# A change to a kernel

A Trainium2 kernel in Tile. Each change is traced through the code before it is run; then its result is given, and at the end why.

## The inputs

From the reference program:

~~~python
D_MODEL = 1024
BATCH = 1
SEQ = 1024
DEPTH = 2
GRID_W = 64
Q_BLOCK = 128
EPS = 1e-6
MIN_FORGET = 1e-20
A_HEADS = 6
A_KV_HEADS = 2
A_GROUP = A_HEADS // A_KV_HEADS
A_HEAD_DIM = 64
A_AXIS_DIM = A_HEAD_DIM // 2
ROPE_THETA = 10000.0
A_WIDTH = A_HEADS * A_HEAD_DIM
A_KV_WIDTH = A_KV_HEADS * A_HEAD_DIM
B_HEADS = 4
B_HEAD_DIM = 48
B_V_DIM = 2 * B_HEAD_DIM
B_QK_WIDTH = B_HEADS * 2 * B_HEAD_DIM
B_WIDTH = B_HEADS * B_V_DIM
C_HEADS = 4
C_KEY_DIM = 64
C_VAL_DIM = 64
C_KEY_WIDTH = C_HEADS * C_KEY_DIM
C_VAL_WIDTH = C_HEADS * C_VAL_DIM
C_CHUNK = 16
D_MIX = A_WIDTH + B_WIDTH + C_VAL_WIDTH
IN_SPLITS = (A_WIDTH, A_KV_WIDTH, A_KV_WIDTH,
             B_QK_WIDTH, B_QK_WIDTH, B_WIDTH,
             C_KEY_WIDTH, C_KEY_WIDTH, C_KEY_WIDTH, C_VAL_WIDTH, C_VAL_WIDTH)
IN_COLS = A_WIDTH + 2 * A_KV_WIDTH + 2 * B_QK_WIDTH + B_WIDTH + 3 * C_KEY_WIDTH + 2 * C_VAL_WIDTH
D_FF = 2816
CONV_W = 3
kernel_name = 'hymba_style_bidir_hybrid_trunk'
def setup_inputs(seed: int = 0) -> dict:
    key = jax.random.key(seed)
    ks = jax.random.split(key, 17)
    f32 = jnp.float32
    def nrm(k, shape, scale):
        return jax.random.normal(k, shape, f32) * scale
    def gain(k, shape):
        return 1.0 + 0.02 * jax.random.normal(k, shape, f32)
    return {
        'x': nrm(ks[0], (BATCH, SEQ, D_MODEL), 1.0),
        'attn_norm': gain(ks[1], (DEPTH, D_MODEL)),
        'w_in': nrm(ks[2], (DEPTH, D_MODEL, IN_COLS), D_MODEL ** -0.5),
        'a_q_norm': gain(ks[3], (DEPTH, A_HEAD_DIM)),
        'a_k_norm': gain(ks[4], (DEPTH, A_HEAD_DIM)),
        'b_q_norm': gain(ks[5], (DEPTH, B_HEAD_DIM)),
        'b_k_norm': gain(ks[6], (DEPTH, B_HEAD_DIM)),
        'b_lambda': nrm(ks[7], (DEPTH, 4, B_HEAD_DIM), 0.1),
        'b_sub_norm': gain(ks[8], (DEPTH, B_WIDTH)),
        'c_lb_logits': nrm(ks[9], (DEPTH, C_KEY_WIDTH), 0.5),
        'c_out_norm': gain(ks[10], (DEPTH, C_VAL_WIDTH)),
        'w_out': nrm(ks[11], (DEPTH, D_MIX, D_MODEL), D_MIX ** -0.5),
        'ffn_norm': gain(ks[12], (DEPTH, D_MODEL)),
        'w_up': nrm(ks[13], (DEPTH, D_MODEL, 2 * D_FF), D_MODEL ** -0.5),
        'conv_w': nrm(ks[14], (DEPTH, CONV_W, D_FF), CONV_W ** -0.5),
        'conv_b': nrm(ks[15], (DEPTH, D_FF), 0.02),
        'w_down': nrm(ks[16], (DEPTH, D_FF, D_MODEL), D_FF ** -0.5),
    }
def setup_inputs(seed=0):
    import zlib
    import numpy as np
    out = dict(_drawn_inputs(seed))
    spreads = {}
    factors = {'a_q_norm': 8.0,
     'a_k_norm': 8.0,
     'b_q_norm': 4.756,
     'b_k_norm': 4.95,
     'b_lambda': 2.768,
     'b_sub_norm': 4.349,
     'c_lb_logits': 3.367,
     'c_out_norm': 6.844,
     'ffn_norm': 2.848,
     'conv_b': 3.957}
    for name, (base, spread) in spreads.items():
        noise = np.random.default_rng([zlib.crc32(name.encode()), seed]).standard_normal(out[name].shape)
        drawn = base * np.exp(spread * noise) if base else spread * noise
        out[name] = __import__('jax').numpy.asarray(drawn.astype(out[name].dtype))
    for name, factor in factors.items():
        out[name] = (out[name] * factor).astype(out[name].dtype)
    return out
~~~

## The kernel

This version passes the check below. Parts that the changes do not touch are left out, as marked.

~~~python
import math
from contextlib import ExitStack
import concourse.bass as bass
import concourse.tile as tile
from concourse import mybir
from concourse._compat import with_exitstack
F32 = mybir.dt.float32
F32R = mybir.dt.float32r
F16 = mybir.dt.float16
U8 = mybir.dt.uint8
AF = mybir.ActivationFunctionType
ALU = mybir.AluOpType
AX = mybir.AxisListType.X
P = 128
D = 1024
T = 1024
KC = D // P
NT = T // P
DEPTH = 2
EPS = 1e-6
MIN_FORGET = 1e-20
D_FF = 2816
NFF = D_FF // P
NGRP = NFF // 2
LEVELS = (1, 2, 4, 8, 16, 32, 64)
A_H, A_KV, A_D = 6, 2, 64
B_H, B_D, B_V = 4, 48, 96
CIN = 256
PP_GA, PP_GF, PP_LB, PP_SUB = 0, 16, 32, 36
PP_CW, PP_CB, PP_N = 44, 44 + 2 * NFF * 3, 44 + 2 * NFF * 4
BR_GQ, BR_GK, BR_BQ, BR_BK, BR_CG, BR_LAM, BR_N = 0, 64, 128, 176, 224, 480, 672
OUT_ORDER = (0, 4, 1, 5, 2, 6, 3, 7)
NSLOT = 13
NR = 8
NX = 16
NWEIGHT = 10
NHALF = 2
ORDER = "b00 b01 b10 b11 b20 b21 b30 b31 a00 a01 a10 a11 a20 a21 a30 a31 a40 a41 a50 a51"
AHEAD = 4
RATIO = (3, 2)
def run_beside(main, beside, last):
    for _ in main:
        for b in list(beside):
            b[2] += b[1]
            while b[2] >= 1.0:
                b[2] -= 1.0
                if next(b[0], False) is False:
                    beside.remove(b)
                    break
    for g, _, _ in beside:
        if g is not last:
            for _ in g:
                pass
class Trunk:
    def __init__(self, ctx, tc, ins, out):
        self.tc, self.nc, self.i, self.out = tc, tc.nc, ins, out
        nc = tc.nc
        self.cp = ctx.enter_context(tc.tile_pool(name="const", bufs=1))
        self.u = ctx.enter_context(tc.tile_pool(name="u", bufs=NSLOT))
        self.x = ctx.enter_context(tc.tile_pool(name="x", bufs=NX))
        self.r8 = ctx.enter_context(tc.tile_pool(name="r8", bufs=NR))
        self.h = ctx.enter_context(tc.tile_pool(name="h", bufs=NHALF))
        self.w = ctx.enter_context(tc.tile_pool(name="w", bufs=NWEIGHT))
        self.sm = ctx.enter_context(tc.tile_pool(name="sm", bufs=4))
        self.lp = ctx.enter_context(tc.tile_pool(name="lp", bufs=1))
        self.dr = ctx.enter_context(tc.tile_pool(name="dr", bufs=1, space=bass.MemoryType.DRAM))
        self.ps2 = ctx.enter_context(tc.tile_pool(name="ps2", bufs=2, space=bass.MemoryType.PSUM))
        self.ps1 = ctx.enter_context(tc.tile_pool(name="ps1", bufs=2, space=bass.MemoryType.PSUM))
        self.n = 0
        def const(name, shape, dt=F32):
            t = self.cp.tile(shape, dt, name=name, tag=name)
            return t
# ... lines 73 to 87 left out
        self.mask = const("mask", [P, 2, len(LEVELS), 64], U8)
        self.late_consts = False
        self.lbp = const("lbp", [P, DEPTH, 4])
        self.rope = const("rope", [P, 2, NT, 32])
        self.fa = const("fa", [P, 2, 4])
        nc.vector.memset(self.fa, A_D**-0.5)
        nc.vector.memset(self.fa[:, 1, 2:4], 1.0)
        self.fb = const("fb", [P, 2, 8])
        nc.vector.memset(self.fb, 1.0)
        for h in range(B_H):
            slope = 2.0 ** (-8.0 * (h + 1) / B_H)
            nc.vector.memset(self.fb[:, h // 2, 4 * (h % 2) : 4 * (h % 2) + 2], B_D**-0.5 / slope)
    def slot(self, shape, dt=F32, name="u"):
        self.n += 1
        return self.u.tile(shape, dt, name=f"{name}_{self.n}", tag="u")
    def half(self, shape, name):
        self.n += 1
        return self.h.tile(shape, F32, name=f"{name}_{self.n}", tag="h")
    def xslot(self, shape, dt=F32, name="x"):
        self.n += 1
        return self.x.tile(shape, dt, name=f"{name}_{self.n}", tag="x")
    def rslot(self, shape, dt=F32, name="r"):
        self.n += 1
        return self.r8.tile(shape, dt, name=f"{name}_{self.n}", tag="r")
    def wslot(self, shape, dt=F32, name="w"):
        self.n += 1
        return self.w.tile(shape, dt, name=f"{name}_{self.n}", tag="w")
    def small(self, shape, dt=F32, name="s", bufs=None):
        self.n += 1
        return self.sm.tile(shape, dt, name=f"{name}_{self.n}", tag=name, bufs=bufs)
    def bank2(self, shape, dt=F32):
        self.n += 1
        return self.ps2.tile(shape, dt, name=f"pa_{self.n}", tag="pa")
    def bank1(self, shape, dt=F32, tag="pb"):
        self.n += 1
        return self.ps1.tile(shape, dt, name=f"{tag}_{self.n}", tag=tag)
    def load_late_consts(self):
        nc = self.nc
        m = self.slot([P, 896], name="mtmp")
        nc.sync.dma_start(m, self.i["c_mask"])
        nc.gpsimd.tensor_copy(self.mask.rearrange("p d l t -> p (d l t)"), m)
        for j in range(2):
            w = self.slot([P, 960], name="ttmp")
            nc.sync.dma_start(w, self.i["c_toep"][j])
            nc.gpsimd.tensor_copy(self.toep[:, 960 * j : 960 * j + 960], w)
        nc.sync.dma_start(self.rope, self.i["c_rope"])
    def rsqrt(self, out, ss, n, shape):
        nc = self.nc
        nc.vector.tensor_scalar(out, ss, 1.0 / n, EPS, op0=ALU.mult, op1=ALU.add)
        w = 1
        for s in shape:
            w *= s
        e = self.mhalf[:, :w]
        nc.gpsimd.tensor_tensor(out, out, e, op=ALU.pow)
# ... lines 142 to 181 left out
        ps = self.bank1([P, NT])
# ... lines 183 to 195 left out
    def mm_feature_major(self, ps, wh, wl, xh, xl, ks):
        nc = self.nc
        n = len(ks)
        for j, k in enumerate(ks):
            for w, x, first, last in ((wh(k), xh[k], j == 0, False), (wh(k), xl[k], False, False), (wl(k), xh[k], False, j == n - 1)):
                for hf in range(2):
                    nc.tensor.matmul(ps[:, hf * 512 : hf * 512 + 512], w, x[:, hf * 512 : hf * 512 + 512], start=first, stop=last)
    def mm_token_major(self, ps, t, W, xh, xl, cols):
        nc = self.nc
        ts = slice(t * P, (t + 1) * P)
        kp = KC // len(W)
        for k in range(KC):
            wh, wl = W[k // kp]
            for x, w, first, last in ((xh[k], wh, k == 0, False), (xh[k], wl, False, False), (xl[k], wh, False, k == KC - 1)):
                nc.tensor.matmul(ps, x[:, ts], w[:, k % kp, :cols], start=first, stop=last)
# ... lines 211 to 214 left out
            def group(name, j, cols):
                kp = 4 if cols == 256 else 2
                for m in range(KC // kp):
                    plan.append((i[name][l, j, m], [P, kp, cols]))
            def blocks(name, js):
                for j in js:
                    plan.append((i[name][l, j], [P, KC, P]))
# ... lines 222 to 241 left out
    def down_order(hf):
        return range(NGRP) if hf == 0 else range(NGRP - 1, -1, -1)
    def prefetch(self, n, raw=1):
        nc = self.nc
        stop = len(self.plan) if self.stop is None else self.stop
        want = min(stop, self.given + n + raw)
        while len(self.raws) < want:
            src, shape = self.plan[len(self.raws)]
            w = self.wslot(shape, name="wraw")
            nc.sync.dma_start(w, src)
            self.raws.append(w)
            split = min(stop, self.given + n)
            while len(self.ready) < min(split, len(self.raws)):
                self.split_next()
        while len(self.ready) < min(stop, self.given + n):
            self.split_next()
    def split_next(self):
        nc = self.nc
        j = len(self.ready)
        w, shape = self.raws[j], self.plan[j][1]
        h = self.wslot(shape, F32R, name="wh")
        lo = self.wslot(shape, F32R, name="wl")
        nc.scalar.activation(h, w, AF.Copy)
        nc.vector.tensor_tensor(lo, w, h, op=ALU.subtract)
        self.ready.append((h, lo))
    def take(self, n=1):
        self.prefetch(n, 0)
        got = self.ready[self.given : self.given + n]
        self.given += n
        return got
    def layer_params(self, l):
        nc = self.nc
        br = self.lp.tile([P, BR_N], F32, name=f"br{l}", tag="br")
        nc.sync.dma_start(br, self.i["p_br"][l])
        self.br = br
        self.gb = self.lp.tile([P, B_D], F32, name=f"gb{l}", tag="gb")
        nc.gpsimd.tensor_tensor(self.gb, br[:, BR_BQ : BR_BQ + B_D], br[:, BR_BK : BR_BK + B_D], op=ALU.mult)
    def lam(self, l):
        nc = self.nc
        init = 0.8 - 0.6 * math.exp(-0.3 * l)
        lp = self.br[:, BR_LAM : BR_LAM + 192].rearrange("p (a b d) -> p a b d", a=2, b=2)
        pr = self.small([P, 2, 48], name="lam_p", bufs=1)
        e = self.small([P, 2], name="lam_e", bufs=1)
        nl = self.small([P, 1], name="nlam", bufs=2)
        nc.vector.tensor_tensor(pr, lp[:, :, 0, :], lp[:, :, 1, :], op=ALU.mult)
        nc.vector.tensor_reduce(e, pr, axis=AX, op=ALU.add)
        nc.scalar.activation(e, e, AF.Exp)
        nc.vector.tensor_tensor(nl, e[:, 1:2], e[:, 0:1], op=ALU.subtract)
        nc.vector.tensor_scalar(nl, nl, -init, None, op0=ALU.add)
        sub = self.small([P, B_H], name="gsub", bufs=2)
        nc.vector.tensor_scalar(sub, self.pp[:, PP_SUB + l * B_H : PP_SUB + (l + 1) * B_H], 1.0 - init, None, op0=ALU.mult)
        return nl, sub
    def proj_cvg(self, p, xh, xl, r):
        nc = self.nc
        W = self.take(2)
# ... lines 297 to 315 left out
    def proj_cz(self, l, p, xh, xl, rbc):
        nc = self.nc
        res = []
        for j in range(3):
# ... lines 320 to 325 left out
            if j == 0:
                s = self.slot([P, T], name="csg")
                nc.scalar.activation(s, z, AF.Sigmoid)
                nc.gpsimd.tensor_tensor(z, z, s, op=ALU.mult)
            else:
                nc.scalar.activation(z, z, AF.Sigmoid)
# ... lines 332 to 336 left out
    def proj_a(self, xh, xl, r):
        nc = self.nc
        gq, gk = (self.br[:, o : o + A_D].unsqueeze(1) for o in (BR_GQ, BR_GK))
        for grp in range(2):
            outs = [(self.aq[4 * grp :],)] * (4, 2)[grp] + [(self.akd[k, 0], self.akd[k, 1]) for k in range(2 * grp)]
            W = self.take(2)
            for t4 in range(NT // 4):
                ps = self.bank2([P, 4, 4, A_D])
                sq = self.slot([P, 4, 4, A_D], name="asq")
                q = self.slot([P, 4, 4, A_D], name="aqr")
                for b in range(4):
                    self.mm_token_major(ps[:, b], 4 * t4 + b, W, xh, xl, 256)
                    if b < 3:
                        yield
                rt = [r[:, t : t + 1] for t in range(4 * t4, 4 * t4 + 4)]
                for b in range(4):
                    nc.scalar.activation(sq[:, b], ps[:, b], AF.Square, scale=rt[b])
                for b in range(4):
                    for hs, g in ((slice(0, 4), gq),) if grp == 0 else ((slice(0, 2), gq), (slice(2, 4), gk)):
                        g = g.broadcast_to([P, hs.stop - hs.start, A_D])
                        nc.vector.scalar_tensor_tensor(q[:, b, hs], ps[:, b, hs], rt[b], g, op0=ALU.mult, op1=ALU.mult)
                yield
                ss = self.small([P, 4, 4], name="ass")
                sf = ss.rearrange("p b h -> p (b h)")
                nc.vector.tensor_reduce(ss, sq, axis=AX, op=ALU.add)
                self.rsqrt(sf, sf, A_D, [16])
                nc.vector.tensor_tensor(ss, ss, self.fa[:, grp].unsqueeze(1).broadcast_to([P, 4, 4]), op=ALU.mult)
                nc.vector.tensor_tensor(q, q, ss.unsqueeze(3).broadcast_to([P, 4, 4, A_D]), op=ALU.mult)
                c, s = (self.rope[:, j, 4 * t4 : 4 * t4 + 4].unsqueeze(2).broadcast_to([P, 4, 8, 32]) for j in range(2))
                qv, sv = (x.rearrange("p b h (y d) -> p b (h y) d", y=2) for x in (q, sq))
                nc.gpsimd.tensor_tensor(sv, qv, s, op=ALU.mult)
                nc.vector.tensor_tensor(qv, qv, c, op=ALU.mult)
                nc.vector.tensor_tensor(q[:, :, :, 0:32], q[:, :, :, 0:32], sq[:, :, :, 32:64], op=ALU.subtract)
                nc.vector.tensor_tensor(q[:, :, :, 32:64], q[:, :, :, 32:64], sq[:, :, :, 0:32], op=ALU.add)
                yield from self.turn([(q[:, 2 * j : 2 * j + 2], A_D, outs, 4 * t4 + 2 * j) for j in range(2)])
                self.prefetch(2, 1)
    def proj_b(self, pr, xh, xl, r):
        nc = self.nc
        W = self.take(4)
        for t2 in range(NT // 2):
            ps = self.bank2([P, 2, 512])
            v = ps[:, :, :384].rearrange("p b (s d) -> p b s d", d=B_D)
            sq = self.slot([P, 2, 8, B_D], name="bsq")
            q = self.slot([P, 2, 8, B_D], name="bqk")
            for b in range(2):
                self.mm_token_major(ps[:, b, :384], 2 * t2 + b, W, xh, xl, 384)
                for e in range(2) if b else ():
                    rt = r[:, 2 * t2 + e : 2 * t2 + e + 1]
                    nc.scalar.activation(sq[:, e], v[:, e], AF.Square, scale=rt)
                    nc.scalar.activation(q[:, e], v[:, e], AF.Copy, scale=rt)
                yield
            ss = self.small([P, 2, 8], name="bss")
            nc.vector.tensor_reduce(ss, sq, axis=AX, op=ALU.add)
            self.rsqrt(ss.rearrange("p b h -> p (b h)"), ss.rearrange("p b h -> p (b h)"), B_D, [16])
            nc.vector.tensor_tensor(ss, ss, self.fb[:, pr].unsqueeze(1).broadcast_to([P, 2, 8]), op=ALU.mult)
            nc.vector.tensor_tensor(q, q, ss.unsqueeze(3).broadcast_to([P, 2, 8, B_D]), op=ALU.mult)
            qv = q.rearrange("p b (j s i) d -> p (b j) s i d", j=2, s=2)[:, :, 0]
            g = self.gb.unsqueeze(1).unsqueeze(1).broadcast_to([P, 4, 2, B_D])
            nc.gpsimd.tensor_tensor(qv, qv, g, op=ALU.mult)
            later = []
            for j in range(2):
                h = 2 * pr + j
                outs = [(self.bq[2 * h :],)] * 2 + [(self.bk[h, k, 0], self.bk[h, k, 1]) for k in range(2)]
                later.append((q[:, :, 4 * j : 4 * j + 4], B_D, outs, 2 * t2))
            yield from self.turn(later)
            self.prefetch(t2 + 1, 1)
    def proj_v(self, xh, xl, r):
        nc = self.nc
        self.v = []
        for grp in range(2):
            W = self.take(2)
            vs = [self.rslot([P, 2, 512], F32R, name="v") for _ in range(NT // 2)]
            self.v.append([vs[t // 2][:, t % 2] for t in range(NT)])
            for t4 in range(NT // 4):
                ps = self.bank2([P, 4, 256])
                for b in range(4):
                    self.mm_token_major(ps[:, b], 4 * t4 + b, W, xh, xl, 256)
                    if b < 3:
                        yield
                ev = [(ps[:, b], r[:, 4 * t4 + b : 4 * t4 + b + 1], self.v[grp][4 * t4 + b]) for b in range(4)]
                for src, rt, v in ev:
                    nc.scalar.activation(v[:, 0:256], src, AF.Copy, scale=rt)
                for src, rt, v in ev:
                    nc.vector.scalar_tensor_tensor(v[:, 256:320], src[:, 192:256], rt, v[:, 192:256], op0=ALU.mult, op1=ALU.subtract)
                    nc.vector.scalar_tensor_tensor(v[:, 320:512], src[:, 0:192], rt, v[:, 0:192], op0=ALU.mult, op1=ALU.subtract)
                yield
                if grp == 0:
                    self.prefetch(2, 0)
    def recurrence(self, p, V, G, q, ff, fb):
        nc = self.nc
        F = (ff, fb)
        KX, QP, TT = [], [], []
# ... lines 429 to 432 left out
        ks = self.slot([P, T], name="ksum")
        nc.gpsimd.tensor_tensor(ks, KX[0], KX[1], op=ALU.add)
        QB = []
        for d in range(2):
# ... lines 437 to 441 left out
            for hd in range(2):
                nc.gpsimd.memset(x[64 - hd * 64 : 128 - hd * 64, :, hd, :], 0.0)
            QB.append(x)
            yield
        nc.vector.tensor_tensor(ks, ks, q, op=ALU.mult)
        ps = self.bank1([P, NT, 2])
        for c in range(NT):
            nc.tensor.matmul(ps[:, c, :], ks[:, c * P : (c + 1) * P], self.hsel, start=True, stop=True)
        dv = self.small([P, NT, 2], name="cdv", bufs=2)
        nc.vector.tensor_copy(dv, ps)
        A = []
        for hd in range(2):
            a = self.rslot([P, NT, P], name="ca")
            nc.gpsimd.tensor_tensor(
                a, self.ident.unsqueeze(1).broadcast_to([P, NT, P]), dv[:, :, hd : hd + 1].broadcast_to([P, NT, P]), op=ALU.mult
            )
            A.append(a.rearrange("p c t -> p (c t)"))
            yield
        cur = [F[0], F[1]]
        off = 0
        for li, h in enumerate(LEVELS):
            nb = 64 // h
            nn = T // (2 * h)
            for d in range(2):
                side = 1 - d
                qv = QP[d].rearrange("p (n w h) -> p n w h", w=2, h=h)
                for hf in range(2):
                    x = QB[d][:, hf]
                    for hd in range(2):
                        rows = slice(hd * 64, hd * 64 + 64)
                        nc.scalar.activation(x[rows, hd, :], qv[rows, hf * nn // 2 : (hf + 1) * nn // 2, side, :], AF.Copy)
                    ps = self.bank1([P, 4, 2, nb, h], tag=("pt", "pb")[d])
# ... lines 474 to 491 left out
        KT = []
# ... lines 493 to 502 left out
        SB = []
        for d in range(2):
            S = self.half([P, NT, 64], "cs")
# ... lines 506 to 509 left out
            for c in order:
                for hd in range(2):
                    rows = slice(hd * 64, hd * 64 + 64)
                    nc.tensor.matmul(ps[rows, c, :], KT[d][:, c, rows], V[:, c, rows], start=True, stop=True)
            for j, c in enumerate(order):
                to = c + 1 if d == 0 else c - 1
                if j == 0:
# ... lines 517 to 520 left out
            for hd in range(2):
                rows = slice(hd * 64, hd * 64 + 64)
                nc.scalar.activation(sb[rows, to, hd, :], S[rows, to, :], AF.Copy)
            SB.append(sb)
            yield
        O = self.slot([P, T], name="oc")
        for hf in range(2):
            ps = self.bank1([P, 4, 2, 64])
            for j in range(4):
                c = 4 * hf + j
                cs = slice(c * P, (c + 1) * P)
                nc.tensor.matmul(ps[:, j], QP[0][:, cs], SB[0][:, c], start=True, stop=False)
                for hd in range(2):
                    nc.tensor.matmul(ps[:, j, hd, :], A[hd][:, cs], V[:, c, hd * 64 : hd * 64 + 64], start=False, stop=False)
                nc.tensor.matmul(ps[:, j], QP[1][:, cs], SB[1][:, c], start=False, stop=True)
                if j % 2:
                    yield
# ... lines 538 to 545 left out
            of = o.rearrange("p (c h) v -> p c (h v)", h=2)
            nc.gpsimd.tensor_tensor(of, of, G[:, 4 * hf : 4 * hf + 4, :], op=ALU.mult)
            yield
            pt = self.bank1([P, 4, P])
            for j in range(4):
                nc.tensor.transpose(pt[:, j, :], of[:, j, :], self.ident)
            nc.scalar.activation(O[:, hf * 512 : hf * 512 + 512], pt.rearrange("p c t -> p (c t)"), AF.Copy)
            yield
        self.O[6 + p] = O
    def turn(self, later):
        now, self.later = self.later, later
        for x in now:
            self.stack(*x)
            yield
    def stack(self, src, w, outs, t0):
        nc = self.nc
        st = self.slot([P, 2, 512], F32R, name="st")
        for b in range(2):
            sp = st[:, b, : 8 * w].rearrange("p (j s d) -> p j s d", s=2, d=w)
            nc.scalar.activation(sp[:, :, 0], src[:, b], AF.Copy)
            nc.gpsimd.tensor_tensor(sp[:, :, 1], src[:, b], sp[:, :, 0], op=ALU.subtract)
        for b in range(2):
            ps = self.bank1([P, 4, P], F32R, tag=("pt", "pb")[b])
            for j in range(4):
                nc.tensor.transpose(ps[: 2 * w, j, :], st[:, b, 2 * j * w : 2 * j * w + 2 * w], self.identr)
            o = st[: 2 * w, b].rearrange("p (j t) -> p j t", j=4)
            nc.scalar.activation(o, ps[: 2 * w], AF.Copy)
            o = o.bitcast(F32)
            ts = slice((t0 + b) * P, (t0 + b + 1) * P)
            nq = sum(len(x) == 1 for x in outs)
            nc.sync.dma_start(outs[0][0].rearrange("j f t -> f j t")[:, :nq, ts], o[:, :nq])
            for j, x in enumerate(outs):
                for i, dst in enumerate(x if len(x) > 1 else ()):
                    src_ = o[i * w : i * w + w, j].unsqueeze(1).broadcast_to([w, 2, P])
                    nc.sync.dma_start(dst.rearrange("(s f) t -> f s t", s=2)[:, :, ts], src_)
    def load(self, src, w, slot):
        x = slot([P, T], F32R, name="qk")
        self.nc.gpsimd.dma_start(x[: 2 * w], src)
        return x
    def prep_a(self, h):
        g = h // 3
        if h % 3 == 0:
            self.ak[g] = [self.load(self.akd[g, i], A_D, self.wslot) for i in range(2)]
            yield
        self.heads["a", h] = [(self.load(self.aq[h], A_D, self.slot), self.ak[g])]
        yield
    def prep_b(self, h):
        subs = []
        for i in range(2):
            k = [self.load(self.bk[h, i, j], B_D, self.wslot) for j in range(2)]
            yield
            subs.append((self.load(self.bq[2 * h + i], B_D, self.slot), k))
            yield
        self.heads["b", h] = subs
    def scores(self, q, kk, rows, t):
        nc = self.nc
        ps = self.bank2([P, T])
        for hf in range(2):
            hs = slice(hf * 512, hf * 512 + 512)
            for w in range(2):
                nc.tensor.matmul(ps[:, hs], q[:rows, t * P : (t + 1) * P], kk[w][:rows, hs], start=w == 0, stop=w == 1)
        return ps
    def probs_a(self, h, qh, Pt):
        nc = self.nc
        ((q, kk),) = self.heads["a", h]
        for t in range(4 * qh, 4 * qh + 4):
            ps = self.scores(q, kk, 2 * A_D, t)
            nm = self.small([P, 1], name="nm", bufs=6)
            nc.vector.tensor_reduce(nm, ps, axis=AX, op=ALU.max, negate=True)
            e = self.xslot([P, T], name="pa")
            z = self.small([P, 1], name="z", bufs=6)
            nc.scalar.activation(e, ps, AF.Exp, bias=nm, accum_out=z)
            nc.vector.reciprocal(z, z)
            nc.gpsimd.tensor_scalar(e, e, z, 1.0, op0=ALU.mult, op1=ALU.mult)
            Pt.append(e)
            yield
    def probs_b(self, h, qh, Pt):
        nc = self.nc
        slope = 2.0 ** (-8.0 * (h + 1) / B_H)
        Z = self.small([P, 4], name="Z", bufs=3)
        self.Z = Z
        for t in range(4 * qh, 4 * qh + 4):
            es = []
            z = self.small([P, 2], name="zb", bufs=6)
            for i, (q, kk) in enumerate(self.heads["b", h]):
                ps = self.scores(q, kk, 2 * B_D, t)
                nm = self.small([P, 1], name="nmb", bufs=6)
                e = self.xslot([P, T], name="pb")
                o = 896 - P * t
                nc.vector.tensor_tensor_reduce(
                    e, ps, self.toep[:, o : o + T], scale=-slope, scalar=3.0e38, op0=ALU.add, op1=ALU.min, accum_out=nm
                )
                nc.scalar.activation(e, e, AF.Exp, bias=nm, scale=-1.0, accum_out=z[:, i : i + 1])
                es.append(e)
                yield
            r = self.small([P, 2], name="zr", bufs=6)
            nc.vector.reciprocal(r, z)
            nc.vector.tensor_copy(Z[:, t % 4 : t % 4 + 1], r[:, 0:1])
            nc.vector.scalar_tensor_tensor(r[:, 1:2], z[:, 0:1], self.nlam, r[:, 1:2], op0=ALU.mult, op1=ALU.mult)
            nc.gpsimd.tensor_scalar(es[1], es[1], r[:, 1:2], 1.0, op0=ALU.mult, op1=ALU.mult)
            nc.gpsimd.tensor_tensor(es[0], es[0], es[1], op=ALU.add)
            Pt.append(es[0])
    def weigh(self, Pt, acc, passes):
        nc = self.nc
        for k2 in range(NT // 2):
            hi = self.xslot([P, 2, 512], F32R, name="pth")
            lo = self.xslot([P, 2, 512], F32R, name="ptl")
            for kk in range(2):
                k = 2 * k2 + kk
                ps = self.bank1([P, 512], tag="pt")
                for t in range(4):
                    nc.tensor.transpose(ps[:, t * P : (t + 1) * P], Pt[t][:, k * P : (k + 1) * P], self.ident)
                nc.scalar.activation(hi[:, kk], ps, AF.Copy)
                nc.vector.tensor_tensor(lo[:, kk], ps, hi[:, kk], op=ALU.subtract)
            for kk in range(2):
                k = 2 * k2 + kk
                ops = [(s, (hi, lo)[w][:, kk, :]) for s, w in passes(k)]
                for j, (s, x) in enumerate(ops):
                    nc.tensor.matmul(acc, s, x, start=k == 0 and j == 0, stop=k == NT - 1 and j == len(ops) - 1)
            yield
    def values_a(self, h, qh, Pt):
        nc = self.nc
        g, c = h // 3, h // 2
        if self.O[c] is None:
            self.O[c] = self.slot([P, T], name="oa")
        O = self.O[c]
        acc = self.bank1([P, 512])
        yield from self.weigh(Pt, acc, lambda k: [(self.v[g][k][:, 192:320], w) for w in range(2)])
        me = slice(64 * (h % 2), 64 * (h % 2) + 64)
        ot = slice(64 - 64 * (h % 2), 128 - 64 * (h % 2))
        tmp = self.half([P, 512], "oat")
        nc.scalar.activation(tmp[me, :], acc[ot, :], AF.Copy)
        nc.vector.tensor_tensor(O[me, qh * 512 : qh * 512 + 512], acc[me, :], tmp[me, :], op=ALU.add)
    def values_b(self, h, qh, Pt):
        nc = self.nc
        Z = self.Z
        acc = self.bank1([P, 512])
        av = acc[:B_V, :]
        def passes(kt):
            v, o = self.v[h // 2][kt], h % 2 * B_V
            vh, vl = v[:, o : o + B_V], v[:, 320 + o : 320 + o + B_V]
            return [(vh, 0), (vh, 1), (vl, 0)]
        yield from self.weigh(Pt, av, passes)
        for j in range(3):
            if self.O[3 + j] is None:
                self.O[3 + j] = self.slot([P, T], name="ob")
        o = self.half([P, 512], "obr")
        sq = self.half([P, 512], "obs")
        nc.scalar.activation(o[:B_V, :], av, AF.Copy, scale=self.gsub[:B_V, h : h + 1])
        nc.scalar.activation(sq[:B_V, :], av, AF.Square)
        pr = self.bank1([P, 4])
        for j in range(4):
            nc.tensor.matmul(pr[:, j : j + 1], sq[:B_V, j * P : (j + 1) * P], self.ones[:B_V, 0:1], start=True, stop=True)
        rs = self.small([P, 4], name="obrs")
        zz = self.small([P, 4], name="obzz")
        nc.vector.tensor_tensor(zz, Z, Z, op=ALU.mult)
        nc.vector.tensor_tensor(rs, pr, zz, op=ALU.mult)
        self.rsqrt(rs, rs, B_V, [4])
        nc.vector.tensor_tensor(rs, rs, Z, op=ALU.mult)
        pb = self.bank1([P, 512])
        for j in range(4):
            dg = self.small([P, P], name="dg", bufs=2)
            nc.vector.tensor_scalar(dg, self.ident, rs[:, j : j + 1], None, op0=ALU.mult)
            nc.tensor.matmul(pb[:B_V, j * P : (j + 1) * P], self.ones[:, :B_V], dg, start=True, stop=True)
        qs = slice(qh * 512, qh * 512 + 512)
        if h < 3:
            nc.vector.tensor_tensor(self.O[3 + h][:B_V, qs], o[:B_V, :], pb[:B_V, :], op=ALU.mult)
        else:
            for j in range(3):
                rj = slice(32 * j, 32 * j + 32)
                nc.vector.tensor_tensor(self.O[3 + j][96:128, qs], o[rj, :], pb[rj, :], op=ALU.mult)
    def prepare(self, units):
        done = set()
        for k, h, _ in units:
            if (k, h) not in done:
                done.add((k, h))
                yield from (self.prep_a if k == "a" else self.prep_b)(h)
    def attention(self, units, side):
        before = None
        for n, (kind, h, qh) in enumerate(units + [(None, 0, 0)]):
            ahead = [u[:2] for u in units[n : n + AHEAD]]
            if kind:
                while (kind, h) not in self.heads:
                    next(side, None)
                Pt = []
                probs = (self.probs_a if kind == "a" else self.probs_b)(h, qh, Pt)
                rate = 1 if kind == "a" else 2
            else:
                probs, rate = iter(()), 1
            live = True
            while live:
                live = False
                for _ in range(rate):
                    live |= next(probs, False) is not False
                if before is not None:
                    live |= next(before, False) is not False
                if any(u not in self.heads for u in ahead):
                    for _ in range(rate):
                        next(side, None)
            if kind:
                before = (self.values_a if kind == "a" else self.values_b)(h, qh, Pt)
    def out_proj(self, l, back, spill):
        nc = self.nc
        mh, ml = [], []
        for c in range(KC):
            h = self.xslot([P, T], F32R, name="mh")
            lo = self.xslot([P, T], F32R, name="ml")
            nc.scalar.activation(h, self.O[c], AF.Copy)
            nc.vector.tensor_tensor(lo, self.O[c], h, op=ALU.subtract)
            mh.append(h)
            ml.append(lo)
        order = [6, 7, 3, 4, 5, 0, 1, 2]
        X, td, acc = [None] * KC, [], None
        self.B = {}
        for n, c in enumerate(OUT_ORDER):
            ((wh, wl),) = self.take()
            self.prefetch(1, 1)
            X[c] = self.slot([P, T], name="X")
            nc.sync.dma_start(X[c], back[c])
            ps = self.bank2([P, T])
            self.mm_feature_major(ps, lambda k: wh[:, k, :], lambda k: wl[:, k, :], mh, ml, order)
            nc.vector.tensor_tensor(X[c], X[c], ps, op=ALU.add)
            nc.sync.dma_start(spill[c], X[c])
            if n == 0:
                acc = self.slot([P, T], name="ssq")
                nc.scalar.activation(acc, X[c], AF.Square)
            else:
                sq = self.slot([P, T], name="sq")
                nc.scalar.activation(sq, X[c], AF.Square)
                (nc.vector if n == KC - 1 else nc.gpsimd).tensor_tensor(acc, acc, sq, op=ALU.add)
            if n == KC - 2:
                self.up_begin(l)
            if c >= 4:
                k = c - 4
                self.B["11", k] = self.split_x(X[k][:, :512], self.gain(l, k), self.rslot)
                d = self.slot([P, 2, 512], name="xd")
                nc.gpsimd.tensor_tensor(d[:, 0], X[k][:, 512:], X[k][:, :512], op=ALU.subtract)
                nc.scalar.activation(d[:, 0], d[:, 0], AF.Copy, scale=self.gain(l, k))
                nc.vector.scalar_tensor_tensor(d[:, 1], X[c][:, 512:], self.gain(l, c), d[:, 0], op0=ALU.mult, op1=ALU.subtract)
                self.B["T2", k] = self.split_x(d[:, 1], None, self.rslot)
                td.append(d)
        return X, td, acc
    def gain(self, l, c):
        return self.pp[:, PP_GF + l * KC + c : PP_GF + l * KC + c + 1]
    def split_x(self, src, g, slot):
        nc = self.nc
        o = slot([P, 2, 512], F32R, name="bo")
        if g is None:
            nc.scalar.activation(o[:, 0], src, AF.Copy)
            nc.vector.tensor_tensor(o[:, 1], src, o[:, 0], op=ALU.subtract)
        else:
            nc.scalar.activation(o[:, 0], src, AF.Copy, scale=g)
            nc.vector.scalar_tensor_tensor(o[:, 1], src, g, o[:, 0], op0=ALU.mult, op1=ALU.subtract)
        return o
    def factors(self, acc):
        nc = self.nc
        ps = self.bank1([P, NT])
# ... lines 803 to 824 left out
        def sub(out, a, b, op=ALU.subtract):
            eng.tensor_tensor(out, a, b, op=op)
        def split(src):
            o = self.wslot([P, 2, 512], F32R, name="wo")
            nc.scalar.activation(o[:, 0], src, AF.Copy)
            nc.vector.tensor_tensor(o[:, 1], src, o[:, 0], op=ALU.subtract)
            return o
# ... lines 832 to 843 left out
    def up_begin(self, l):
        self.ops = list(self.up_weights(l, 0, self.nc.vector))
# ... lines 846 to 870 left out
            def product(j, x, tag):
                ps = self.bank2([P, 512]) if tag == "pa" else self.bank1([P, 512], tag=tag)
                for k in range(4):
                    for u, v in ((0, 0), (0, 1), (1, 0)):
                        st, mv = ops[j][:, u, k * P : (k + 1) * P], self.B[x, k][:, v]
                        nc.tensor.matmul(ps, st, mv, start=k + u + v == 0, stop=k == 3 and u == 1)
                o = next(ahead, None)
                if o is not None:
                    self.ops.append(o)
                return ps
            def add(out, x, y):
                nc.vector.tensor_tensor(out, x, y, op=ALU.add)
# ... lines 883 to 905 left out
    def gate(self, l, f, g, rbc):
# ... lines 907 to 915 left out
        nc.scalar.activation(t, t, AF.Gelu)
        nc.gpsimd.tensor_tensor(t, t, rbc, op=ALU.mult)
        return t
    def down(self, H, spill, out):
        nc = self.nc
        X, kept = [], {}
        def operand(f, slot):
            raw = self.rslot([P, T], name="hraw")
            nc.sync.dma_start(raw, H[f])
            h, lo = slot([P, T], F32R, name="hh"), slot([P, T], F32R, name="hl")
            nc.scalar.activation(h, raw, AF.Copy)
            nc.vector.tensor_tensor(lo, raw, h, op=ALU.subtract)
            return h, lo
        for q in range(2):
            order = list(self.down_order(q))
            acc = None
            for n, g in enumerate(order):
                ((w, wl),) = self.take()
                self.prefetch(1, 1)
                fs = (2 * g, 2 * g + 1)
                if n == 0:
                    ops = [kept[f] if f in kept else operand(f, self.xslot) for f in fs]
                else:
                    ops = ahead
                if q == 0 and fs[0] >= 14:
                    kept.update(zip(fs, ops))
                if n + 1 < NGRP:
                    nx = (2 * order[n + 1], 2 * order[n + 1] + 1)
                    ahead = [kept[f] if q and f in kept else operand(f, self.slot if q or 8 <= f < 14 else self.xslot) for f in nx]
                if n == NGRP - 2:
                    for c in range(4):
                        x = self.rslot([P, T], name="X")
                        nc.sync.dma_start(x, spill[4 * q + c])
                        X.append(x)
                if acc is None:
                    acc = {}
                    for c in (0, 2, 3, 1) if q == 0 else range(4):
# ... lines 953 to 955 left out
                        else:
                            acc[c] = [self.bank1([P, 512], tag=("pt", "pb")[c % 2]) for _ in range(2)]
                for c in acc:
                    for hf in range(2):
                        hs = slice(hf * 512, hf * 512 + 512)
                        for j, (hh, hl) in enumerate(ops):
                            for a, x in ((w, hh), (w, hl), (wl, hh)):
                                first = n == 0 and j == 0 and a is w and x is hh
                                last = n == NGRP - 1 and j == 1 and a is wl
                                nc.tensor.matmul(acc[c][hf], a[:, j, c * P : (c + 1) * P], x[:, hs], start=first, stop=last)
                        if n == NGRP - 1:
                            x = X[4 * q + c][:, hs]
                            nc.vector.tensor_tensor(x, x, acc[c][hf], op=ALU.add)
                    if n == NGRP - 1 and out is not None:
                        nc.sync.dma_start(out[4 * q + c], X[4 * q + c])
        return X
    def layer(self, l, X, last):
        nc = self.nc
        self.layer_params(l)
        xh, xl, r, rbc = self.norm(X, PP_GA + l * KC)
        if l == 0:
            back = self.i["xT"]
            self.load_late_consts()
            self.lower_bounds()
        else:
            back = self.spill
            for c in range(KC):
                nc.sync.dma_start(back[c], X[c])
        self.O = [None] * KC
        self.aq = self.dr.tile([A_H, 2 * A_D, T], F32, name=f"aq{l}")
        self.akd = self.dr.tile([A_KV, 2, 2 * A_D, T], F32, name=f"ak{l}")
        self.bq = self.dr.tile([2 * B_H, 2 * B_D, T], F32, name=f"bq{l}")
        self.bk = self.dr.tile([B_H, 2, 2, 2 * B_D, T], F32, name=f"bk{l}")
        units = [(k, int(h), int(q)) for k, h, q in ORDER.split()]
        self.heads, self.ak = {}, [None] * A_KV
        side = self.prepare(units)
        self.later = []
        def main():
            for p in range(2):
                yield from self.proj_cvg(p, xh, xl, r)
                yield from self.proj_cz(l, p, xh, xl, rbc)
                beside.append([self.recurrence(p, *self.cvg, *self.cz), RATIO[p], 0.0])
                yield from self.proj_b(p, xh, xl, r)
            yield from self.proj_a(xh, xl, r)
            yield from self.turn([])
            for j, _ in enumerate(self.proj_v(xh, xl, r)):
                if j == 4:
                    beside.append([side, 1, 0.0])
                yield
        beside = []
        run_beside(main(), beside, side)
        self.nlam, self.gsub = self.lam(l)
        self.attention(units, side)
        self.prefetch(1, 1)
        X, td, acc = self.out_proj(l, back, self.mid[l])
        self.stop = self.stops[2 * l + 1]
        self.up(l, X, td, acc, self.hidden[l])
        X = self.down(self.hidden[l], self.mid[l], self.out if last else None)
        self.stop = (self.stops + [None])[2 * l + 2] if not last else None
        return X
    def run(self):
        nc = self.nc
        X = []
        for c in range(KC):
            x = self.rslot([P, T], name="X")
            nc.sync.dma_start(x, self.i["xT"][c])
            X.append(x)
        self.weight_plan()
        self.spill = self.dr.tile([KC, P, T], F32, name="spill")
        self.mid = [self.dr.tile([KC, P, T], F32, name=f"mid{l}") for l in range(DEPTH)]
        self.hidden = [self.dr.tile([NFF, P, T], F32, name=f"hid{l}") for l in range(DEPTH)]
        for l in range(DEPTH):
            X = self.layer(l, X, l == DEPTH - 1)
@with_exitstack
def kernel_body(ctx: ExitStack, tc: tile.TileContext, ins: dict, out: bass.AP):
    Trunk(ctx, tc, ins, out).run()
def _constants():
# ... lines 1033 to 1043 left out
    tok = np.arange(P)
    for li, h in enumerate(LEVELS):
        blk, side = tok // (2 * h), (tok // h) % 2
        for d in range(2):
            t = tok[side == 1 - d]
            ok = (blk[:, None] == blk[t][None, :]) & (side[:, None] == d)
            mask[:, d, li, :] = ok
    return {
# ... lines 1052 to 1056 left out
def _layout(x, attn_norm, w_in, a_q_norm, a_k_norm, b_q_norm, b_k_norm, b_lambda, b_sub_norm,
            c_lb_logits, c_out_norm, w_out, ffn_norm, w_up, conv_w, conv_b, w_down):
    import numpy as np
    L = DEPTH
    a = {}
    a["xT"] = x[0].T.reshape(KC, P, T)
    half = np.concatenate([np.arange(0, 16), np.arange(32, 48), np.arange(16, 32), np.arange(48, 64)])
    st = dict(aq=0, ak=384, av=512, bq=640, bk=1024, bv=1408, cq=1792, cff=2048, cfb=2304, cv=2560, cg=2816)
    def blocks(w, cols):
        v = w[:, :, cols].reshape(L, KC, P, len(cols) // P, P)
        return v.transpose(0, 3, 2, 1, 4)
    def groups(w, cols, n):
        kp = 4 if n == 256 else 2
        v = w[:, :, cols].reshape(L, KC // kp, kp, P, len(cols) // n, n)
        return v.transpose(0, 4, 1, 3, 2, 5)
    r = lambda name, n, off=0: st[name] + off + np.arange(n)
    a["w_cz"] = blocks(w_in, np.concatenate([r(k, P, P * p) for p in range(2) for k in ("cq", "cff", "cfb")]))
    a["w_cvg"] = groups(w_in, np.concatenate([r(k, P, P * p) for p in range(2) for k in ("cv", "cg")]), 256)
    heads = [st["aq"] + h * 64 + half for h in range(6)] + [st["ak"] + h * 64 + half for h in range(2)]
    a["w_aqk"] = groups(w_in, np.concatenate(heads), 256)
    a["w_b"] = groups(w_in, np.concatenate([r(k, 96, 96 * h) for h in range(B_H) for k in ("bq", "bk")]), 384)
    a["w_v"] = groups(w_in, np.concatenate([c for j in range(2) for c in (r("bv", 192, 192 * j), r("av", 64, 64 * j))]), 256)
    rows = [np.arange(384)]
# ... lines 1080 to 1098 left out
def kernel(**inputs):
# ... lines 1100 to 1104 left out
    ins = {k: nc.dram_tensor(k, v.shape, mybir.dt.from_np(v.dtype), kind="ExternalInput").ap() for k, v in arrays.items()}
    out = nc.dram_tensor("outT", (KC, P, T), F32, kind="ExternalOutput").ap()
# ... lines 1107 to 1112 left out
~~~

## The check

Each version is built for the chip and then run in the instruction-level simulator with its race detector on. The run must end, and the outputs must be finite and agree with the reference within bounds. A version can fail by a data race, a semaphore race, a deadlock, NaN or inf, wrong values, a read of memory that it has not written, or a refusal by the build. The simulator fills memory that was never written with NaN and refuses most reads of bytes that still belong to an earlier tile. Tile gives a tile its slot at its first write; tiles of one tag take their slots in the order in which the code first writes them, while other ready work may be reordered; a deadlock over slots is found when the kernel is built.

## Change 1, to the kernel above

~~~diff
--- before.py
+++ after.py
@@ -37,6 +37,9 @@
 NHALF = 2
 ORDER = "b00 b01 b10 b11 b20 b21 b30 b31 a00 a01 a10 a11 a20 a21 a30 a31 a40 a41 a50 a51"
 AHEAD = 4
+V_FIRST = 0
+V_LOAD = 6
+V_PROBS = 4
 RATIO = (3, 2)
 def run_beside(main, beside, last):
     for _ in main:
@@ -605,21 +608,25 @@
             for w in range(2):
                 nc.tensor.matmul(ps[:, hs], q[:rows, t * P : (t + 1) * P], kk[w][:rows, hs], start=w == 0, stop=w == 1)
         return ps
-    def probs_a(self, h, qh, Pt):
+    def start(self, unit, slot, fused=False):
+        kind, h, qh = unit
+        Pt = []
+        return Pt, (self.probs_a if kind == "a" else self.probs_b)(h, qh, Pt, slot, fused)
+    def probs_a(self, h, qh, Pt, slot, fused):
         nc = self.nc
         ((q, kk),) = self.heads["a", h]
         for t in range(4 * qh, 4 * qh + 4):
             ps = self.scores(q, kk, 2 * A_D, t)
             nm = self.small([P, 1], name="nm", bufs=6)
             nc.vector.tensor_reduce(nm, ps, axis=AX, op=ALU.max, negate=True)
-            e = self.xslot([P, T], name="pa")
+            e = slot([P, T], name="pa")
             z = self.small([P, 1], name="z", bufs=6)
             nc.scalar.activation(e, ps, AF.Exp, bias=nm, accum_out=z)
             nc.vector.reciprocal(z, z)
             nc.gpsimd.tensor_scalar(e, e, z, 1.0, op0=ALU.mult, op1=ALU.mult)
             Pt.append(e)
             yield
-    def probs_b(self, h, qh, Pt):
+    def probs_b(self, h, qh, Pt, slot, fused):
         nc = self.nc
         slope = 2.0 ** (-8.0 * (h + 1) / B_H)
         Z = self.small([P, 4], name="Z", bufs=3)
@@ -630,7 +637,7 @@
             for i, (q, kk) in enumerate(self.heads["b", h]):
                 ps = self.scores(q, kk, 2 * B_D, t)
                 nm = self.small([P, 1], name="nmb", bufs=6)
-                e = self.xslot([P, T], name="pb")
+                e = slot([P, T], name="pb")
                 o = 896 - P * t
                 nc.vector.tensor_tensor_reduce(
                     e, ps, self.toep[:, o : o + T], scale=-slope, scalar=3.0e38, op0=ALU.add, op1=ALU.min, accum_out=nm
@@ -642,8 +649,11 @@
             nc.vector.reciprocal(r, z)
             nc.vector.tensor_copy(Z[:, t % 4 : t % 4 + 1], r[:, 0:1])
             nc.vector.scalar_tensor_tensor(r[:, 1:2], z[:, 0:1], self.nlam, r[:, 1:2], op0=ALU.mult, op1=ALU.mult)
-            nc.gpsimd.tensor_scalar(es[1], es[1], r[:, 1:2], 1.0, op0=ALU.mult, op1=ALU.mult)
-            nc.gpsimd.tensor_tensor(es[0], es[0], es[1], op=ALU.add)
+            if fused:
+                nc.vector.scalar_tensor_tensor(es[0], es[1], r[:, 1:2], es[0], op0=ALU.mult, op1=ALU.add)
+            else:
+                nc.gpsimd.tensor_scalar(es[1], es[1], r[:, 1:2], 1.0, op0=ALU.mult, op1=ALU.mult)
+                nc.gpsimd.tensor_tensor(es[0], es[0], es[1], op=ALU.add)
             Pt.append(es[0])
     def weigh(self, Pt, acc, passes):
         nc = self.nc
@@ -727,8 +737,7 @@
             if kind:
                 while (kind, h) not in self.heads:
                     next(side, None)
-                Pt = []
-                probs = (self.probs_a if kind == "a" else self.probs_b)(h, qh, Pt)
+                Pt, probs = self.first if n == 0 else self.start((kind, h, qh), self.xslot)
                 rate = 1 if kind == "a" else 2
             else:
                 probs, rate = iter(()), 1
@@ -999,12 +1008,18 @@
             yield from self.proj_a(xh, xl, r)
             yield from self.turn([])
             for j, _ in enumerate(self.proj_v(xh, xl, r)):
-                if j == 4:
+                if j == V_FIRST:
+                    while units[0][:2] not in self.heads:
+                        next(side)
+                if j == V_LOAD:
                     beside.append([side, 1, 0.0])
+                if j >= V_PROBS and units[0][:2] in self.heads:
+                    next(self.first[1], None)
                 yield
         beside = []
+        self.nlam, self.gsub = self.lam(l)
+        self.first = self.start(units[0], self.slot, True)
         run_beside(main(), beside, side)
-        self.nlam, self.gsub = self.lam(l)
         self.attention(units, side)
         self.prefetch(1, 1)
         X, td, acc = self.out_proj(l, back, self.mid[l])
~~~

### Trace

1. The hunks in order.
 - Constants: `V_FIRST = 0`, `V_LOAD = 6`, `V_PROBS = 4`.
 - New `start`, which returns `Pt` and a generator. `probs_a` gains `slot` and `fused`, and its `e` comes from `slot` (tag "u" or "x").
 - `probs_b`: the same for `e`, tile name "pb".
 - `probs_b`: with `fused`, one VectorE `scalar_tensor_tensor` replaces two GpSimd operations.
 - `attention`: unit 0 uses `self.first`; the others use `start(..., self.xslot)`.
 - `layer`: at `j == V_FIRST` the side generator is driven until head b0 is loaded; `side` joins `beside` at j = 6, where it was 4; from j = 4 the first unit is advanced one step per trip; `lam` moves ahead of `run_beside`. Tags touched include "w" (k loads), "u" (q and e), "x", and PSUM "pa".

2. Lazy start. `self.first = self.start(units[0], self.slot, True)` runs before `self.heads["b", 0]` exists. `probs_b` contains `yield`, so its body starts only at the first `next`. That comes at j = 4 and is guarded by `units[0][:2] in self.heads`. The name is bound by then, so this closes.

3. `lam` earlier. It reads `self.br` (loaded in `layer_params(l)`) and `self.pp` (a constant), and writes `nlam`, `lam_p`, `lam_e` and `gsub`, none of which the projections use in the printed lines. `self.nlam` is set before `probs_b` reads it. Closed.

4. The fused operation: `scalar_tensor_tensor(es[0], es[1], r[:, 1:2], es[0], op0=mult, op1=add)` gives es1·r + es0, the same value as the two removed operations. All operands are SBUF tiles over 128 partitions starting at partition 0, so there are no two quadrants. Output and second input coincide exactly, element on element. Closed.

5. `self.Z`. Do the values of b00 see a Z not fully written? Unit 0 needs nine `next` calls to finish (eight yields, then the tail that copies the last column). Trips j = 4 to 15 give twelve, so b00 is finished before `attention`. `values_b` of b00 then starts after b01's probabilities have set `self.Z`. Its tail runs on the fifth `next`, in the round where b01 gets its ninth and tenth, and those come first. Which unit's Z is read is unaltered by the diff. Closed.

6. DRAM order. The k and q loads at j = 0 read `self.bk` and `self.bq`. The last stacks are issued by `yield from self.turn([])` ahead of `proj_v`, so the writes are traced before the loads. Closed.

7. How many side steps does j = 0 take? In `prep_b(0)`: k pair, yield; q, yield; k pair, yield; q, yield. `self.heads["b", h] = subs` stands after the loop, so it executes only on the fifth `next`. That call then leaves `prep_b(0)`, `prepare` skips (b, 0, 1), and `prep_b(1)` issues its first pair `k = [self.load(self.bk[h, i, j], B_D, self.wslot) for j in range(2)]` before the next yield. So j = 0 issues six k tiles of tag "w": four for head 0 and two for head 1.

8. What holds tag "w" (`NWEIGHT = 10`) at j = 0? `proj_a` ends each block with `self.prefetch(2, 1)`. After its second group this leaves the two weight pieces of `proj_v` group 0 split (two `wh`, two `wl`) and one further raw piece, group 1's first. `W = self.take(2)` hands out the four. The limit `stop` is set in `weight_plan`, left out; it must still cover group 1, because `take(2)` there needs two ready pieces. So W0 holds 4 and raw0 holds 1. With the six k tiles this makes 11 for 10 slots: the sixth k must wait for a release.

9. When does `proj_v` ask for group 1's split? `if grp == 0: self.prefetch(2, 0)` runs after the fourth yield of a block, thus between j = 3 and j = 4, after the six k loads. Inside `prefetch`, raw1 is loaded first, then `split_next` writes h0, lo0, h1, lo1. The order of first writes on the tag is therefore k1 to k6, raw1, h0, lo0, h1, lo1.

10. What frees slots? W0's four are freed by the last group 0 matmul. raw0 is freed by `nc.vector.tensor_tensor(lo, w, h, op=ALU.subtract)` for lo0. Assigning:
 - W0 releases 4: k6, raw1, h0, lo0 take them.
 - raw0 releases 1: h1 takes it.
 - lo1 finds none. Live are six k, raw1, h0, lo0 and h1 = 10.
 
 raw1 is read by the instruction that writes lo1, so it cannot go first. h1 is also read there, and h0 and lo0 are read by the group 1 matmuls, which need the whole of `W = self.take(2)` (`W[k // kp]` reaches the second pair at k = 4).

11. Can a k tile go instead? Head 0's four k tiles are in `self.heads["b", 0]` and are read by b00 and by b01 (`ORDER` begins "b00 b01"). b00 may well run, since its `e` tiles are in tag "u". b01 takes `e` from `self.xslot`. In `norm`, left out, `xh` and `xl` are made: sixteen [P, T] tiles, read by `mm_token_major` as `xh[k]`, `xl[k]` for k to 7. Of the printed pools only "x", with `NX = 16`, can hold sixteen at once ("u" has 13, "r" 8, "w" 10). They stay live until the last group 1 matmul, which waits for lo1. Each b01 score tile is read only by an instruction that writes such an `e`, and tag "pa" has two slots. So b01 cannot complete, and head 0's keys stay. Head 1's two are read by b10 and b11, later still. The cycle closes: lo1 → a k slot → b01 → an x slot → group 1 matmuls → lo1.

12. Does the code before the change have the same count? There the prefetch preceded the first k, as `side` joined at j = 4. W0 4, raw0, raw1, h0, lo0, h1, lo1 = 10, exactly full, with both raws released after. Then k loads follow, using those two slots and W0's four. The difference is only the order, and that order is what the diff alters.

13. Could reordering of ready work save it? Tiles of one tag are first written in code order, so lo1 cannot pass the six k loads, and moving other work does not create an eleventh slot.

14. Tag "u", briefly: b00 keeps four `Pt` tiles plus up to two in work, beside two q tiles per head and the recurrence outputs. The recurrence's share lies in left-out lines, so no total is formed; the finding does not need it.

15. Weighing. The arithmetic, the handling of `self.Z` and the DRAM order hold. The fault met first is the slot cycle on tag "w": six keys plus five weight tiles that must be live together make 11 for 10 slots. It does not depend on timing, and it already appears in layer 0. The forecast is a deadlock over slots found at the build.

Verdict before the run: it deadlocks (chance of passing: 6 in 100).

### Result

The version deadlocked.

~~~text
DeadlockException: Deadlock detected!
Tile pt_498_4394 (needed by I-4395, InstMatmult from kernel.py::667) is waiting for a slot of tag 'pt' of pool 'ps1' (bufs=2); all of that tag's slots are held by pt_486_4347, pt_487_4354.
Tile wl_419_3863 (needed by I-3865, InstTensorTensor from kernel.py::268) is waiting for a slot of tag 'w' of pool 'w' (bufs=10); all of that tag's slots are held by qk_407_3756, qk_408_3758, qk_410_3762, qk_411_3764, qk_413_3768, qk_414_3770, wh_416_3858, wh_418_3862, wl_417_3859, wraw_415_3856.
Tile pa_477_4326 (needed by I-4327, InstMatmult from kernel.py::609) is waiting for a slot of tag 'pa' of pool 'ps2' (bufs=2); all of that tag's slots are held by pa_444_4029, pa_467_4198.
If the tiles on a line above must be live at the same time, raise bufs= for their tag or give some of them another tag.
  line 1122, in kernel: with tile.TileContext(nc, schedule_with_timeline_sim=True) as tc:
~~~

## Trying a fix

Steps 7 to 11 found this. The six held qk tiles (407 to 414) are the early keys; wraw_415, wh_416, wl_417 and wh_418 fill the remaining w slots, so wl_419 waits. The group 1 split must precede the keys, which V_FIRST = 0 prevents.

~~~diff
--- before.py
+++ after.py
@@ -38,5 +38,5 @@
 ORDER = "b00 b01 b10 b11 b20 b21 b30 b31 a00 a01 a10 a11 a20 a21 a30 a31 a40 a41 a50 a51"
 AHEAD = 4
-V_FIRST = 0
+V_FIRST = 4
 V_LOAD = 6
 V_PROBS = 4
~~~

At j = 4, prefetch(2, 0) has already been traced: ten weight tiles fill tag w. The two raws then free slots for two keys, and group 0's four weights free the other four. Group 0's last pa tile also precedes the first score. Tag u is the main risk: two recurrence outputs, seven q tiles and four Pt tiles likely make 13 of 13, though all b00 e tiles precede the last q. Left-out lines may hold more. Chance of passing: 84 in 100.

The patched version passed the check.

The run confirms the order that `V_FIRST = 4` gives on tag "w", in both layers; it says nothing of the exact total on tag "u", and the patched version was not run on a chip. The patch cures the fault and gives up the key loads at j = 0. "must precede the keys" is too strong: with four keys ahead, 4 + 5 = 9 fit. Registering head 0 before `prep_b` runs on into head 1 is another place to mend; that version was not run.

## Why change 1 failed

The deciding rule, from the check's text, is that tiles of one tag are first written in code order, so a later weight tile cannot pass a key that waits or holds. Before the change, `side` joined at j = 4, after `self.prefetch(2, 0)`. All of group 1's weights therefore stood ahead of the first key, and a late key could only wait for them, never block them.

On a chip. The build stops while the instructions are being ordered, so no program exists and nothing reaches a chip.

The trace in hindsight. Steps 7 to 11 decided it. Step 8's stop limit and step 11's claim that xh and xl fill tag "x" rest on left-out lines (`weight_plan`, `norm`). The message confirms the first, since group 1's split was under way, but it does not list tag "x". The blocked tag that it reports for b01's scores is "pa", which step 11 mentions but does not use to close its cycle; by the tile numbers the tiles in its two slots are likely group 1's own, which wait for lo1. The link through "x" stays unconfirmed. Step 14 left tag "u" uncounted; the message does not list it as blocked, and the patched version passed.

To carry over. When loads into a shared tag are moved ahead of a prefetch in code order, recount the tiles that must be live together at each later first write on that tag, including those a generator issues past the point where its result is registered.
